# A change to a kernel

A Trainium2 kernel in Tile. Each change is traced through the code before it is run; then its result is given, and at the end why.

## The inputs

From the reference program:

~~~python
D_MODEL = 1024
BATCH = 1
SEQ = 512
DEPTH = 1
MEM_LEN = 256
POOL_WINDOWS = (2, 4, 8, 16)
POOL_GROUPS = 4
POOL_GROUP_DIM = D_MODEL // 8
POOL_DIM = POOL_GROUPS * POOL_GROUP_DIM
MLA_HEADS = 8
QK_NOPE_DIM = 128
QK_ROPE_DIM = 64
V_HEAD_DIM = 128
Q_LORA_RANK = 384
KV_LORA_RANK = 256
MLA_V_DIM = MLA_HEADS * V_HEAD_DIM
ROPE_THETA = 10000.0
Q_BLOCK = 128
XATTN_HEADS = 4
XATTN_HEAD_DIM = 128
XATTN_DIM = XATTN_HEADS * XATTN_HEAD_DIM
N_BRANCHES = 3
IN_SPLIT_SIZES = (POOL_DIM, Q_LORA_RANK, KV_LORA_RANK, QK_ROPE_DIM, XATTN_DIM, N_BRANCHES * D_MODEL)
D_IN = sum(IN_SPLIT_SIZES)
N_GROUPS = 4
EXPERTS_PER_GROUP = 8
N_EXPERTS = N_GROUPS * EXPERTS_PER_GROUP
TOP_K = 2
D_EXPERT = D_MODEL // 4
MOE_BLOCK = 128
RMS_EPS = 1e-6
NEG_INF = -1e30
kernel_name = "hybrid_pool_mla_memxattn_hmoe"
~~~

The reference program's inputs, by name, type and shape:

~~~text
x: float32 [1, 512, 1024]
mem: float32 [1, 256, 1024]
positions: int32 [1, 512]
mix_norm_g: float32 [1, 1024]
w_in: float32 [1, 1024, 4800]
gate_b: float32 [1, 3, 1024]
q_norm_g: float32 [1, 384]
w_uq: float32 [1, 384, 1536]
kv_norm_g: float32 [1, 256]
w_uk: float32 [1, 256, 1024]
w_uv: float32 [1, 256, 1024]
pool_w: float32 [1, 4, 128, 128]
pool_scale: float32 [1, 512]
mem_norm_g: float32 [1, 1024]
w_mem_kv: float32 [1, 1024, 1024]
w_br_pool: float32 [1, 512, 1024]
w_br_mla: float32 [1, 1024, 1024]
w_br_mem: float32 [1, 512, 1024]
w_out: float32 [1, 1024, 1024]
ffn_norm_g: float32 [1, 1024]
w_router_group: float32 [1, 1024, 4]
b_router_group: float32 [1, 4]
w_router_expert: float32 [1, 1024, 32]
b_router_expert: float32 [1, 32]
w_gate_e: float32 [1, 32, 1024, 256]
w_up_e: float32 [1, 32, 1024, 256]
w_down_e: float32 [1, 32, 256, 1024]
final_norm_g: float32 [1024]
~~~

## The kernel

This version passes the check below.

~~~python
from contextlib import ExitStack
import numpy as np
import concourse.bass as bass
import concourse.tile as tile
from concourse import mybir
from concourse._compat import with_exitstack
F32 = mybir.dt.float32
F32R = mybir.dt.float32r
BF16 = mybir.dt.bfloat16
I32 = mybir.dt.int32
AF = mybir.ActivationFunctionType
OP = mybir.AluOpType
AX = mybir.AxisListType.X
PSUM = bass.MemoryType.PSUM
DRAM = bass.MemoryType.DRAM
T = 512
D = 1024
MEM = 256
KD = 8
HEADS = 8
XHEADS = 4
WINDOWS = (2, 4, 8, 16)
NG = 4
EPG = 8
NE = 32
DE = 256
CAP = 64
EPS = 1e-6
NEG = -1e30
C_IDENT, C_ONES, C_IOTA1, C_TOKS, C_IO4, C_IO32 = 0, 128, 256, 320, 448, 452
C_TOKID, C_TILE, C_INVF, C_SGN, C_CNT, C_END = 484, 488, 492, 493, 494, 558
B_IDENT, B_ONES, B_MASK, B_TRI = 0, 128, 256, 384
P_MIX, P_MEM, P_Q, P_KV, P_PS, P_GB, P_FFN, P_END = 0, 8, 16, 19, 21, 25, 49, 57
@with_exitstack
def trunk_and_moe(ctx, tc, a, out):
    nc = tc.nc
    v, s, g, pe = nc.vector, nc.scalar, nc.gpsimd, nc.tensor
    def pool(name, **kw):
        return tc.tile_pool(name=name, bufs=1, reuse_waits="tile", **kw)
    opened = []
    class Scope:
        def __init__(self, name, **kw):
            self.cm = pool(name, **kw)
            self.p = self.cm.__enter__()
            opened.append(self)
        def close(self):
            self.cm.__exit__(None, None, None)
            opened.remove(self)
    cst = Scope("cst").p
    U = Scope("u").p
    G2s = Scope("g2")
    G2 = G2s.p
    G1s = Scope("g1", side="right")
    G1 = G1s.p
    dram = Scope("dram", space=DRAM).p
    PAs = Scope("pa", space=PSUM)
    PA = PAs.p
    n = [0]
    def nm(b):
        n[0] += 1
        return f"{b}{n[0]}"
    def ut(dt=F32, shape=(128, 512)):
        return U.tile(list(shape), dt, tag="u", name=nm("u"), bufs=25)
    def gt(dt=F32, shape=(128, 512)):
        return G1.tile(list(shape), dt, tag="g", name=nm("g"), bufs=36)
    def mt(dt=F32, shape=(128, 512)):
        return G2.tile(list(shape), dt, tag="m", name=nm("m"), bufs=6)
    def rt(dt=F32, shape=(128, 1024)):
        return U.tile(list(shape), dt, tag="r", name=nm("r"), bufs=3)
    def bank(p, tag, bufs, shape=(128, 512)):
        return p.tile(list(shape), F32, tag=tag, name=nm(tag), bufs=bufs)
    def mmb():
        return bank(PA, "mm", 4)
    K = cst.tile([128, C_END], F32, name="K")
    PR = cst.tile([128, P_END], F32, name="PR")
    KB = cst.tile([128, 512], BF16, name="KB")
    ident = K[:, C_IDENT:C_IDENT + 128]
    ones = K[:, C_ONES:C_ONES + 128]
    eps = cst.tile([128, 1], F32, name="eps")
    wr = cst.tile([128, KD, 36], F32, name="wr")
    brb = cst.tile([128, 36], F32, name="brb")
    sync = nc.sync
    def sub_lo(lo, x, hi, eng):
        eng.tensor_tensor(lo, x, hi.bitcast(F32), op=OP.subtract)
    def split(hi, lo, x, eng=None, scale=None):
        if scale is None:
            s.copy(hi, x)
            sub_lo(lo, x, hi, eng or v)
        else:
            s.activation(hi, x, AF.Copy, scale=scale)
            v.scalar_tensor_tensor(lo, x, scale, hi.bitcast(F32), op0=OP.mult, op1=OP.subtract)
    def rsqrt(dst, ms, inv):
        s.activation(dst, ms, AF.Sqrt, bias=eps[:, 0:1], scale=inv)
        v.reciprocal(dst, dst)
    chunks = [("w_in", c, 1024) for c in range(6)]
    chunks += [("w_in", c, 1024) for c in range(6, 10)]
    chunks += [("w_mk", c, 1024) for c in range(4)] + [("w_mv", c, 1024) for c in range(4)]
    chunks += [("w_in", c, 1024) for c in range(10, 14)]
    chunks += [("w_in", 14 + b * 8 + d, 1024) for b in (1, 0, 2) for d in range(KD)]
    chunks += [("w_bpm", d, 1024) for d in range(KD)]
    chunks += [("w_r_", 0, 384), ("w_v", 0, 512), ("w_qk", 0, 640)]
    for h in range(HEADS):
        if h + 1 < HEADS:
            chunks.append(("w_qk", h + 1, 640))
        if h < 6:
            chunks.append(("w_v", (h + 1) // 2, 512) if h % 2 else ("w_r_", h // 2 + 1, 384))
    chunks += [("w_bl", d, 1024) for d in range(KD)] + [("w_o", d, 1024) for d in range(KD)]
    LD = 3
    class Stream:
        raw, done, at = {}, {}, 0
        nload = nsplit = 0
        def load(self, upto):
            while self.nload < min(upto, len(chunks)):
                name, i, cols = chunks[self.nload]
                r = rt()
                sync.dma_start(r[:, :cols], a[name][i])
                self.raw[self.nload] = r
                self.nload += 1
        def split(self, upto):
            while self.nsplit < min(upto, len(chunks)):
                c = self.nsplit
                self.load(c + 1)
                cols = chunks[c][2]
                r = self.raw.pop(c)
                hi = G2.tile([128, 1024], F32R, tag="wh", name=nm("wh"), bufs=3)
                lo = G2.tile([128, 1024], F32R, tag="wl", name=nm("wl"), bufs=3)
                s.copy(hi[:, :cols], r[:, :cols])
                name = chunks[c][0]
                on_v = name in ("w_bl", "w_o") or c < 2 or (name in ("w_mk", "w_mv") and c % 2)
                sub_lo(lo[:, :cols], r[:, :cols], hi[:, :cols], v if on_v else g)
                self.done[c] = (hi, lo)
                self.nsplit += 1
        def use(self, name, i, ahead=2):
            c = self.at
            assert chunks[c][:2] == (name, i), (chunks[c], name, i)
            self.at += 1
            self.split(c + 1 + ahead)
            self.load(self.nsplit + LD)
            return self.done.pop(c)
    WS = Stream()
    def mm3(ps, terms, start=True, stop=True):
        m = len(terms)
        for i, (lh, ll, rh, rl) in enumerate(terms):
            pe.matmul(ps, lhsT=lh, rhs=rh, start=start and i == 0, stop=False)
            pe.matmul(ps, lhsT=lh, rhs=rl, start=False, stop=False)
        for i, (lh, ll, rh, rl) in enumerate(terms):
            pe.matmul(ps, lhsT=ll, rhs=rh, start=False, stop=stop and i == m - 1)
    def kterms(w, rhs, n=KD, base=0):
        return [(w[0][:, (base + k) * 128:(base + k + 1) * 128], w[1][:, (base + k) * 128:(base + k + 1) * 128], rhs[k][0], rhs[k][1])
                for k in range(n)]
    late = []
    def defer(n, f):
        late.append([n, f])
    def tick():
        for e in late:
            e[0] -= 1
        for e in [e for e in late if e[0] <= 0]:
            late.remove(e)
            e[1]()
    order = tc.manual_schedule()
    order.__enter__()
    sync.dma_start(PR, a["params"])
    g.memset(eps, EPS)
    xs, acc, acc2 = [], None, None
    sqs = []
    for k in range(KD):
        xr = mt()
        sync.dma_start(xr, a["xT"][:, k])
        if k == 0:
            WS.load(1)
        if k == 4:
            WS.load(2)
        h, l = ut(F32R), ut(F32R)
        gk = PR[:, P_MIX + k:P_MIX + k + 1]
        split(h, l, xr, scale=gk)
        if k == 0:
            WS.split(1)
        xs.append((h, l))
        sq = gt()
        if k % 2:
            s.activation(sq, xr, AF.Square)
            if acc is None:
                acc = sq
            else:
                v.tensor_tensor(acc, acc, sq, op=OP.add)
        else:
            g.tensor_tensor(sq, xr, xr, op=OP.mult)
            if acc2 is None:
                acc2 = sq
            else:
                sqs.append(sq)
    sync.dma_start(K, a["consts"])
    for sq in sqs:
        v.tensor_tensor(acc2, acc2, sq, op=OP.add)
    v.tensor_tensor(acc, acc, acc2, op=OP.add)
    rx = gt()
    def unit(name, i, rhs):
        w = WS.use(name, i)
        ps = mmb()
        mm3(ps, kterms(w, rhs))
        tick()
        return ps
    def inproj(c):
        return unit("w_in", c, xs)
    def scaled(ps, alloc, eng=None):
        z = alloc()
        v.tensor_tensor(z, ps, rx, op=OP.mult)
        return z
    def squared(z):
        q = gt()
        s.activation(q, z, AF.Square)
        return q
    def latent_norm(sq):
        ps = mmb()
        for i, q in enumerate(sq):
            pe.matmul(ps, lhsT=ones, rhs=q, start=i == 0, stop=i == len(sq) - 1)
        r = gt()
        rsqrt(r, ps, 1.0 / (128 * len(sq)))
        return r
    def latent_end(zs, r, gcol, res):
        for i, z in enumerate(zs):
            v.scalar_tensor_tensor(z, z, PR[:, gcol + i:gcol + i + 1], r, op0=OP.mult, op1=OP.mult)
            h, l = gt(F32R), gt(F32R)
            split(h, l, z, g)
            res.append((h, l))
    ms = []
    macc = [None]
    def mem_prep(k2):
        mr = mrs[k2]
        h, l = ut(F32R, (128, 2, MEM)), ut(F32R, (128, 2, MEM))
        for j in range(2):
            split(h[:, j], l[:, j], mr[:, j], scale=PR[:, P_MEM + 2 * k2 + j:P_MEM + 2 * k2 + j + 1])
            ms.append((h[:, j], l[:, j]))
        sq = gt()
        s.activation(sq, mr.rearrange("p a b -> p (a b)"), AF.Square)
        if macc[0] is None:
            macc[0] = sq
        else:
            g.tensor_tensor(macc[0], macc[0], sq, op=OP.add)
    mrs = []
    for k2 in range(4):
        mrs.append(gt(F32, (128, 2, MEM)))
    p0 = inproj(0)
    for k2 in range(4):
        sync.dma_start(mrs[k2], a["memT"][:, 2 * k2:2 * k2 + 2])
    pwr = gt()
    sync.dma_start(pwr, a["pool_w"])
    p1 = inproj(1)
    ps = mmb()
    pe.matmul(ps, lhsT=ones, rhs=acc, start=True, stop=True)
    rsqrt(rx, ps, 1.0 / D)
    sync.dma_start(wr, a["w_r"])
    sync.dma_start(brb, a["b_r"].broadcast_to([128, 36]))
    kb, pos, ang = gt(), gt(I32), gt()
    sync.dma_start(kb, a["consts_b"])
    sync.dma_start(pos, a["positions"].broadcast_to([128, T]))
    s.copy(KB, kb)
    v.tensor_copy(ang, pos)
    v.tensor_scalar(ang, ang, K[:, C_INVF:C_INVF + 1], None, op0=OP.mult)
    ckv, cq = [], []
    p2 = inproj(2)
    zk = [scaled(p0, gt), scaled(p1, gt)]
    sk = [squared(z) for z in zk]
    p3 = inproj(3)
    mem_prep(0)
    zq = [scaled(p2, gt)]
    sq_ = [squared(zq[0])]
    p4 = inproj(4)
    mem_prep(1)
    zq.append(scaled(p3, gt))
    sq_.append(squared(zq[1]))
    rk = latent_norm(sk)
    p5 = inproj(5)
    zq.append(scaled(p4, gt))
    sq_.append(squared(zq[2]))
    latent_end(zk, rk, P_KV, ckv)
    yp = [None] * 4
    pw = gt(F32R), gt(F32R)
    split(*pw, pwr, g)
    kr = None
    rm = gt()
    rmp = cst.tile([128, 2], F32, name="rmp")
    for gi, w in enumerate(WINDOWS):
        pu = inproj(6 + gi)
        if gi == 0:
            kr = scaled(p5, gt)
            rq = latent_norm(sq_)
            mem_prep(2)
        if gi == 1:
            mem_prep(3)
        u = scaled(pu, mt)
        if gi == 3:
            st = mmb()
            pe.matmul(st[:, :MEM], lhsT=ones, rhs=macc[0][:, :MEM], start=True, stop=True)
            s.activation(rm[:, :MEM], st[:, :MEM], AF.Sqrt, bias=eps[:, 0:1], scale=1.0 / D)
            st = mmb()
            for j in range(2):
                pe.matmul(st[:, j:j + 1], lhsT=macc[0][:, j * 128:(j + 1) * 128], rhs=ones[:, 0:1], start=True, stop=True)
            rsqrt(rmp, st[:, 0:2], 1.0 / D)
            v.reciprocal(rm[:, :MEM], rm[:, :MEM])
        cur = u
        d = 1
        while d < w:
            nx = mt()
            v.tensor_tensor(nx[:, d:], cur[:, d:], cur[:, :T - d], op=OP.add)
            v.tensor_copy(nx[:, :d], cur[:, :d])
            cur = nx
            d *= 2
        e = w - 1
        v.tensor_tensor(cur[:, :e], cur[:, :e], K[:, C_CNT + 16 * gi:C_CNT + 16 * gi + e], op=OP.mult)
        v.scalar_tensor_tensor(cur, cur, 1.0 / w, u, op0=OP.mult, op1=OP.subtract)
        h, l = mt(F32R), mt(F32R)
        split(h, l, cur, g)
        def mix(gi=gi, h=h, l=l):
            ps = mmb()
            sl = slice(gi * 128, (gi + 1) * 128)
            mm3(ps, [(pw[0][:, sl], pw[1][:, sl], h, l)])
            yh, yl = gt(F32R), gt(F32R)
            split(yh, yl, ps, scale=PR[:, P_PS + gi:P_PS + gi + 1])
            yp[gi] = (yh, yl)
        defer(2, mix)
        if gi == 1:
            latent_end(zq, rq, P_Q, cq)
        if gi == 2:
            g.tensor_tensor(macc[0][:, :MEM], macc[0][:, :MEM], macc[0][:, MEM:], op=OP.add)
    km = []
    for h_ in range(XHEADS):
        w = WS.use("w_mk", h_)
        ps = mmb()
        mm3(ps[:, :MEM], kterms(w, ms))
        tick()
        t = mt()
        v.tensor_tensor(t[:, :MEM], ps[:, :MEM], rm[:, :MEM], op=OP.mult)
        kk = gt(F32R)
        split(kk[:, :MEM], kk[:, MEM:], t[:, :MEM])
        km.append(kk)
    vps = [mmb(), mmb()]
    for c in range(4):
        w = WS.use("w_mv", c)
        for j in range(2):
            js = slice(j * 128, (j + 1) * 128)
            mm3(vps[j], [(ms[2 * c + i][0][:, js], ms[2 * c + i][1][:, js], w[0][:, i * 512:(i + 1) * 512], w[1][:, i * 512:(i + 1) * 512])
                         for i in range(2)], start=c == 0, stop=c == 3)
    vm = []
    for j in range(2):
        h, l = gt(F32R), gt(F32R)
        split(h, l, vps[j], scale=rmp[:, j:j + 1])
        vm.append((h, l))
    xq = []
    for h_ in range(XHEADS):
        z = scaled(inproj(10 + h_), mt)
        h, l = ut(F32R), ut(F32R)
        split(h, l, z, scale=128.0 ** -0.5)
        xq.append((h, l))
    def softmax(S, w):
        st4 = cst.tile([128, 4], F32, tag="st4", name=nm("st4"), bufs=6)
        v.reduce_max(st4[:, 0:1], S[:, :w], axis=AX, negate=True)
        P = mt()
        s.activation(P[:, :w], S[:, :w], AF.Exp, bias=st4[:, 0:1], accum_out=st4[:, 1:2])
        def finish():
            v.reciprocal(st4[:, 2:3], st4[:, 1:2])
            v.tensor_scalar(P[:, :w], P[:, :w], st4[:, 2:3], None, op0=OP.mult)
        return P, finish
    def ptile():
        return G2.tile([128, 1664], F32R, tag="pt", name=nm("pt"), bufs=2)
    G1big = cst.tile([128, KD, T], F32, tag="acc", name="g1big", bufs=1)
    gates = [[None] * KD for _ in range(3)]
    gext = []
    def gate_alloc(b, d):
        if b == 1:
            return G1big[:, d]
        if b == 0 or d == 0:
            return ut()
        if d <= 5:
            return gt()
        if not gext:
            gext.append(ptile())
        return gext[0][:, (d - 6) * 512:(d - 5) * 512].bitcast(F32)
    sig = []
    def gate_units():
        for b in (1, 0, 2):
            for d in range(KD):
                w = WS.use("w_in", 14 + b * 8 + d)
                ps = mmb()
                tm = kterms(w, xs)
                for k, (lh, ll, rh, rl) in enumerate(tm):
                    pe.matmul(ps, lhsT=lh, rhs=rh, start=k == 0, stop=False)
                    pe.matmul(ps, lhsT=lh, rhs=rl, start=False, stop=False)
                    if k == 5:
                        yield
                for k, (lh, ll, rh, rl) in enumerate(tm):
                    pe.matmul(ps, lhsT=ll, rhs=rh, start=False, stop=k == KD - 1)
                t = gate_alloc(b, d)
                v.tensor_tensor(t, ps, rx, op=OP.mult)
                gates[b][d] = t
                c = P_GB + b * 8 + d
                f = (lambda t=t, c=c: s.activation(t, t, AF.Sigmoid, bias=PR[:, c:c + 1]))
                if sig is not None and mem_busy[0]:
                    sig.append(f)
                else:
                    f()
                yield
    mem_busy = [True]
    GU = gate_units()
    def fill():
        next(GU, None)
        tick()
    ym = []
    for h_ in range(XHEADS):
        qh, ql = xq[h_]
        ph, pl = ptile(), ptile()
        Ps = []
        for i in range(4):
            S = bank(PA, "s", 2)
            qs = slice(i * 128, (i + 1) * 128)
            mm3(S[:, :MEM], [(qh[:, qs], ql[:, qs], km[h_][:, :MEM], km[h_][:, MEM:])])
            P, fin = softmax(S, MEM)
            Ps.append(P)
            defer(1, fin)
            if i % 2:
                fill()
        for i in range(4):
            qs = slice(i * 128, (i + 1) * 128)
            tp = bank(PA, "tp", 2, (128, 4, 128))
            for j in range(2):
                pe.transpose(tp[:, j], Ps[i][:, j * 128:(j + 1) * 128], ident)
            dh = ph[:, :1024].rearrange("p (j q) -> p j q", j=2)[:, :, qs]
            dl = pl[:, :1024].rearrange("p (j q) -> p j q", j=2)[:, :, qs]
            split(dh, dl, tp[:, 0:2])
            if i % 2:
                fill()
        ps = mmb()
        hs = slice(h_ * 128, (h_ + 1) * 128)
        mm3(ps, [(vm[j][0][:, hs], vm[j][1][:, hs], ph[:, j * T:(j + 1) * T], pl[:, j * T:(j + 1) * T]) for j in range(2)])
        h, l = gt(F32R), gt(F32R)
        split(h, l, ps)
        ym.append((h, l))
        fill()
    sgn = K[:, C_SGN:C_SGN + 1]
    TWO_PI = 2.0 * np.pi
    c1 = 6.28125
    c2 = 2029.0 / 2 ** 20
    c3 = float(TWO_PI - c1 - c2)
    MAGIC = 12582912.0
    PI_LO = 3.1415925
    def table(quarter):
        t, m = gt(), mt()
        v.tensor_scalar(m, ang, 1.0 / TWO_PI, 0.25 * quarter, op0=OP.mult, op1=OP.add)
        v.tensor_scalar(m, m, MAGIC, -MAGIC, op0=OP.add, op1=OP.add)
        v.scalar_tensor_tensor(t, m, -c1, ang, op0=OP.mult, op1=OP.add)
        v.scalar_tensor_tensor(t, m, -c2, t, op0=OP.mult, op1=OP.add)
        v.scalar_tensor_tensor(t, m, -c3, t, op0=OP.mult, op1=OP.add)
        v.tensor_scalar(t, t, float(np.pi / 2) * quarter, PI_LO, op0=OP.add, op1=OP.min)
        v.tensor_scalar(t, t, -PI_LO, None, op0=OP.max)
        return t
    def swap(src):
        b = mt()
        for q in range(4):
            o = (q ^ 1) * 32
            s.copy(b[q * 32:(q + 1) * 32], src[o:o + 32])
        return b
    cos = table(1)
    fill()
    sin = table(0)
    fill()
    s.activation(cos, cos, AF.Sin)
    s.activation(sin, sin, AF.Sin)
    v.tensor_scalar(sin, sin, sgn, None, op0=OP.mult)
    b = swap(kr)
    v.tensor_tensor(kr, kr, cos, op=OP.mult)
    v.tensor_tensor(b, b, sin, op=OP.mult)
    v.tensor_tensor(kr, kr, b, op=OP.add)
    K2, kl = gt(F32R), gt(F32R)
    split(K2, kl, kr)
    mem_busy[0] = False
    for f in sig:
        f()
    for _ in GU:
        tick()
    part = gates[0]
    for d in range(KD):
        w = WS.use("w_bpm", d)
        res = []
        for j, y in enumerate((yp, ym)):
            ps = mmb()
            mm3(ps, kterms(w, y, 4, 4 * j))
            res.append(ps)
        v.tensor_tensor(part[d], res[0], part[d], op=OP.mult)
        v.tensor_tensor(gates[2][d], res[1], gates[2][d], op=OP.mult)
        g.tensor_tensor(part[d], part[d], gates[2][d], op=OP.add)
        gates[2][d] = None
    scale = 192.0 ** -0.5
    Q2, V, QK, PT, yb = {}, {}, {}, {}, [None] * HEADS
    def proj_r(p):
        w = WS.use("w_r_", p)
        ps = mmb()
        mm3(ps, kterms(w, cq, 3))
        x, b = mt(), swap(ps)
        v.tensor_tensor(x, ps, cos, op=OP.mult)
        g.tensor_tensor(b, b, sin, op=OP.mult)
        g.tensor_tensor(x, x, b, op=OP.add)
        Q2[p] = [gt(F32R), gt(F32R)]
        def rest():
            A, B = Q2[p]
            s.activation(A[0:64], x[0:64], AF.Copy, scale=scale)
            s.activation(B[64:128], x[64:128], AF.Copy, scale=scale)
            v.scalar_tensor_tensor(A[64:128], x[0:64], scale, A[0:64].bitcast(F32), op0=OP.mult, op1=OP.subtract)
            v.scalar_tensor_tensor(B[0:64], x[64:128], scale, B[64:128].bitcast(F32), op0=OP.mult, op1=OP.subtract)
        defer(3, rest)
    def proj_v(p, half, w):
        if half == 0:
            V[p] = []
        ps = mmb().rearrange("p (a b) -> p a b", a=2)
        for i in range(2):
            ts_ = slice((2 * half + i) * 128, (2 * half + i + 1) * 128)
            mm3(ps[:, i], [(ckv[k][0][:, ts_], ckv[k][1][:, ts_], w[0][:, k * 256:(k + 1) * 256], w[1][:, k * 256:(k + 1) * 256])
                           for k in range(2)])
        h, l = ut(F32R, (128, 2, 256)), ut(F32R, (128, 2, 256))
        split(h, l, ps)
        V[p] += [(h[:, 0], l[:, 0]), (h[:, 1], l[:, 1])]
    def proj_q(h_):
        w = WS.use("w_qk", h_)
        ps = mmb()
        mm3(ps, kterms(w, cq, 3))
        qh, ql = ut(F32R), ut(F32R)
        split(qh, ql, ps, scale=scale)
        QK[h_] = [qh, ql, w]
    def proj_k(h_):
        w = QK[h_].pop()
        ps = mmb()
        mm3(ps, kterms(w, ckv, 2, 3))
        kh, kl_ = ut(F32R), ut(F32R)
        split(kh, kl_, ps)
        QK[h_] += [kh, kl_]
    def scores(h_, i):
        qh, ql, kh, kl_ = QK[h_]
        A = Q2[h_ // 2][h_ % 2]
        rb = slice((h_ % 2) * 64, (h_ % 2) * 64 + 64)
        w = (i + 1) * 128
        qs = slice(i * 128, w)
        S = bank(PA, "s", 2)
        mm3(S[:, :w], [(qh[:, qs], ql[:, qs], kh[:, :w], kl_[:, :w])], stop=False)
        pe.matmul(S[:, :w], lhsT=A[:, qs], rhs=K2[:, :w], start=False, stop=False)
        pe.matmul(S[:, :w], lhsT=A[rb, qs], rhs=kl[rb, :w], start=False, stop=False)
        pe.matmul(S[:, i * 128:w], lhsT=KB[:, 0:128], rhs=KB[:, B_MASK:B_MASK + 128], start=False, stop=True)
        P, fin = softmax(S, w)
        PT[h_, i] = P
        defer(1, fin)
    def trans(h_, i):
        P = PT.pop((h_, i))
        if i == 3:
            PT[h_] = (ptile(), ptile())
        ph, pl = PT[h_]
        tp = bank(PA, "tp", 2, (128, 4, 128))
        for j in range(i + 1):
            pe.transpose(tp[:, j], P[:, j * 128:(j + 1) * 128], ident)
        split(score_blocks(ph, i), score_blocks(pl, i), tp[:, :i + 1])
    def mix_v(h_):
        ph, pl = PT.pop(h_)
        vv = V[h_ // 2]
        ps = mmb()
        hs = slice((h_ % 2) * 128, (h_ % 2) * 128 + 128)
        for j in range(4):
            o, wd_ = 512 * j, T - j * 128
            mm3(ps[:, j * 128:], [(vv[j][0][:, hs], vv[j][1][:, hs], ph[:, o:o + wd_], pl[:, o:o + wd_])], start=j == 0, stop=j == 3)
        h, l = gt(F32R), gt(F32R)
        split(h, l, ps)
        yb[h_] = (h, l)
    proj_r(0)
    tick()
    w = WS.use("w_v", 0)
    proj_v(0, 0, w)
    tick()
    proj_v(0, 1, w)
    tick()
    proj_q(0)
    tick()
    proj_k(0)
    tick()
    bl = {}
    def lat(d, ks, stop=False):
        if d not in bl:
            bl[d] = (WS.use("w_bl", d, max(2 - d, 0) if d < 3 else 2), mmb())
        w, ps = bl[d]
        tm = [(w[0][:, k * 128:(k + 1) * 128], w[1][:, k * 128:(k + 1) * 128], yb[k][0], yb[k][1]) for k in ks]
        mm3(ps, tm, start=ks[0] == 0, stop=stop)
    for h_ in range(HEADS):
        last = h_ == HEADS - 1
        scores(h_, 3)
        tick()
        if h_:
            trans(h_ - 1, 0)
        if last:
            lat(0, [0, 1, 2, 3])
        else:
            proj_q(h_ + 1)
        tick()
        if h_:
            mix_v(h_ - 1)
            tick()
        scores(h_, 2)
        tick()
        if last:
            lat(0, [4, 5])
        else:
            proj_k(h_ + 1)
        tick()
        trans(h_, 3)
        scores(h_, 1)
        tick()
        if last:
            lat(0, [6])
            lat(1, [0, 1])
        elif h_ < 6:
            p = h_ // 2 + 1
            if h_ % 2:
                w = WS.use("w_v", p)
                proj_v(p, 0, w)
            else:
                proj_r(p)
        tick()
        trans(h_, 2)
        scores(h_, 0)
        tick()
        if last:
            lat(1, [2, 3, 4])
        elif h_ < 6 and h_ % 2:
            proj_v(p, 1, w)
        tick()
        trans(h_, 1)
    tick()
    lat(1, [5, 6])
    trans(7, 0)
    lat(2, [0, 1, 2])
    mix_v(7)
    lat(2, [3, 4, 5, 6])
    merged = []
    mx = []
    def merge(d):
        ps = bl[d][1]
        t = mt()
        v.tensor_tensor(t, ps, G1big[:, d], op=OP.mult)
        v.tensor_tensor(t, t, part[d], op=OP.add)
        if d < 4:
            h, l = ut(F32R), ut(F32R)
        elif d == 4:
            h, l = ut(F32R), mt(F32R)
        else:
            if not mx:
                mx.extend([ptile(), ptile()])
            h, l = (e[:, (d - 5) * 512:(d - 4) * 512] for e in mx)
        split(h, l, t, v if d == KD - 1 else g)
        merged.append((h, l))
    for d in range(3):
        lat(d, [7], stop=True)
        if d == 0:
            WS.split(WS.at + 1)
        merge(d)
    for d in range(3, KD):
        lat(d, list(range(KD)), stop=True)
        merge(d)
    G1s.close()
    W1 = Scope("w1", side="right").p
    W = {}
    def load_expert(e):
        p, q, b = (W1, "a", 3) if e % 5 < 3 else (W2, "b", 2)
        gu = p.tile([128, KD, 2 * DE], F32, tag="gu" + q, name=nm("gu"), bufs=b)
        wd = p.tile([128, 2, D], F32, tag="wd" + q, name=nm("wd"), bufs=b)
        sync.dma_start(gu, a["w_e"][e, :, 0:4096].rearrange("p (k f) -> p k f", k=KD))
        sync.dma_start(wd, a["w_e"][e, :, 4096:6144].rearrange("p (k f) -> p k f", k=2))
        W[e] = (gu, wd)
    X2 = []
    ssum = None
    def o_unit(d, ks):
        if d not in bl:
            bl[d] = (WS.use("w_o", d), (mmb() if d < 2 else bank(PB, "mm", 2)))
        w, ps = bl[d]
        tm = kterms(w, merged)
        if ks == 0:
            for k in range(5):
                pe.matmul(ps, lhsT=tm[k][0], rhs=tm[k][2], start=k == 0, stop=False)
                pe.matmul(ps, lhsT=tm[k][0], rhs=tm[k][3], start=False, stop=False)
        else:
            for k in range(5, KD):
                pe.matmul(ps, lhsT=tm[k][0], rhs=tm[k][2], start=False, stop=False)
                pe.matmul(ps, lhsT=tm[k][0], rhs=tm[k][3], start=False, stop=False)
            for k in range(KD):
                pe.matmul(ps, lhsT=tm[k][1], rhs=tm[k][2], start=False, stop=k == KD - 1)
    def o_post(d, xr, xg):
        for t in range(4):
            pe.matmul(lgs[t][:, 0:36], lhsT=xg[:, t * 128:(t + 1) * 128], rhs=wr[:, d], start=d == 0, stop=d == KD - 1)
        tp = bank(PB, "tr", 2, (128, 4, 128))
        for t in range(4):
            pe.transpose(tp[:, t], xg[:, t * 128:(t + 1) * 128], ident)
        h, l = ut(F32R, (128, 4, 128)), ut(F32R, (128, 4, 128))
        split(h, l, tp)
        X2.append((h, l))
        tp = bank(PB, "tr", 2, (128, 4, 128))
        for t in range(4):
            pe.transpose(tp[:, t], xr[:, t * 128:(t + 1) * 128], ident)
        s.copy(ACC[:, :, d], tp)
    bl.clear()
    ACC = cst.tile([128, 4, KD, 128], F32, tag="acc", name="ACC", bufs=1)
    PAs.close()
    PBs = Scope("pb", space=PSUM)
    PB = PBs.p
    mmb = lambda: bank(PB, "mm", 2)
    lgs = [bank(PB, "lg", 4, (128, 64)) for _ in range(4)]
    pend = None
    for d in range(KD):
        xr = mt()
        sync.dma_start(xr, a["xT"][:, d])
        o_unit(d, 0)
        if pend:
            o_post(*pend)
        o_unit(d, 1)
        v.tensor_tensor(xr, bl[d][1], xr, op=OP.add)
        xg = mt()
        s.activation(xg, xr, AF.Copy, scale=PR[:, P_FFN + d:P_FFN + d + 1])
        sq = mt()
        if d == KD - 1:
            s.activation(sq, xr, AF.Square)
        else:
            g.tensor_tensor(sq, xr, xr, op=OP.mult)
        if ssum is None:
            ssum = sq
        else:
            (v if d == KD - 1 else g).tensor_tensor(ssum, ssum, sq, op=OP.add)
        pend = (d, xr, xg)
        if 1 <= d <= 3:
            load_expert(d - 1)
    o_post(*pend)
    st = mmb()
    for t in range(4):
        pe.matmul(st[:, t:t + 1], lhsT=ssum[:, t * 128:(t + 1) * 128], rhs=ones[:, 0:1], start=True, stop=True)
    G2s.close()
    W2 = Scope("w2").p
    load_expert(3)
    load_expert(4)
    r2 = cst.tile([128, 4], F32, name="r2")
    rsqrt(r2, st[:, 0:4], 1.0 / D)
    R1 = ut(F32, (128, 4, 128))
    L = R1[:, :, 0:36]
    for t in range(4):
        v.scalar_tensor_tensor(L[:, t], lgs[t][:, 0:36], r2[:, t:t + 1], brb, op0=OP.mult, op1=OP.add)
    sm = cst.tile([128, 16, 4], F32, name="sm")
    def bc(x, *shape):
        while len(x.shape) < len(shape):
            x = x.unsqueeze(len(x.shape))
        return x.broadcast_to(list(shape))
    def row(c, w):
        return K[:, c:c + w].unsqueeze(1).broadcast_to([128, 4, w])
    def first_max(dst, x, tmp, mx, ix, c, w):
        v.tensor_reduce(mx, x, axis=AX, op=OP.max)
        v.tensor_tensor(tmp, x, bc(mx, 128, 4, w), op=OP.is_equal)
        v.scalar_tensor_tensor(tmp, tmp, -100.0, row(c, w), op0=OP.mult, op1=OP.add)
        v.tensor_reduce(ix, tmp, axis=AX, op=OP.min)
        v.tensor_tensor(dst, tmp, bc(ix, 128, 4, w), op=OP.is_equal)
    R2 = ut(F32, (128, 4, 128))
    Lg = L[:, :, 0:4]
    og = R2[:, :, 0:4]
    tg = R2[:, :, 4:8]
    first_max(og, Lg, tg, sm[:, 0], sm[:, 1], C_IO4, 4)
    pen = R2[:, :, 8:12]
    v.tensor_scalar(pen, og, -1.0, 1e30, op0=OP.add, op1=OP.mult)
    Le = R2[:, :, 32:64]
    v.tensor_tensor(Le.rearrange("p t (a b) -> p t a b", a=4), L[:, :, 4:36].rearrange("p t (a b) -> p t a b", a=4),
                    pen.unsqueeze(3).broadcast_to([128, 4, 4, 8]), op=OP.add)
    A1 = R2[:, :, 64:96]
    A2 = R2[:, :, 96:128]
    t32 = R1[:, :, 64:96]
    first_max(A1, Le, t32, sm[:, 2], sm[:, 3], C_IO32, 32)
    v.scalar_tensor_tensor(Le, A1, NEG, Le, op0=OP.mult, op1=OP.add)
    first_max(A2, Le, t32, sm[:, 4], sm[:, 5], C_IO32, 32)
    Ab = ut(BF16, (128, 4, 32))
    v.tensor_tensor(Ab, A1, A2, op=OP.add)
    cps = bank(PB, "mm", 2, (128, 4, 32))
    for t in range(4):
        for j in range(t):
            pe.matmul(cps[:, t], lhsT=KB[:, B_ONES:B_ONES + 128], rhs=Ab[:, j], start=j == 0, stop=False)
        pe.matmul(cps[:, t], lhsT=KB[:, B_TRI:B_TRI + 128], rhs=Ab[:, t], start=t == 0, stop=True)
    code = cst.tile([128, 4, NE], F32, name="code")
    v.scalar_tensor_tensor(code, cps, 1.0, Ab, op0=OP.add, op1=OP.mult)
    t4 = R1[:, :, 36:40]
    v.tensor_tensor(t4, Lg, bc(sm[:, 0], 128, 4, 4), op=OP.subtract)
    s.activation(t4, t4, AF.Exp)
    v.tensor_reduce(sm[:, 6], t4, axis=AX, op=OP.add)
    v.tensor_tensor(sm[:, 7], sm[:, 4], sm[:, 2], op=OP.subtract)
    s.activation(sm[:, 8], sm[:, 7], AF.Exp)
    v.scalar_tensor_tensor(sm[:, 9], sm[:, 8], 1.0, sm[:, 6], op0=OP.add, op1=OP.mult)
    v.reciprocal(sm[:, 10], sm[:, 9])
    v.tensor_tensor(sm[:, 11], sm[:, 10], sm[:, 8], op=OP.mult)
    Wd = R1[:, :, 96:128]
    v.tensor_tensor(t32, A1, bc(sm[:, 10], 128, 4, 32), op=OP.mult)
    v.tensor_tensor(Wd, A2, bc(sm[:, 11], 128, 4, 32), op=OP.mult)
    v.tensor_tensor(Wd, Wd, t32, op=OP.add)
    tok = K[:, C_TOKID:C_TOKID + 4]
    INF = cst.tile([128, 4, NE // 2, 8], F32R, name="INF")
    def pairs(x):
        return x.rearrange("p t (a b) -> p t a b", b=2)
    v.tensor_copy(INF[:, :, :, 0:2], pairs(Wd))
    v.tensor_tensor(INF[:, :, :, 2:4], pairs(Wd), INF[:, :, :, 0:2].bitcast(F32), op=OP.subtract)
    v.tensor_copy(INF[:, :, :, 4], bc(r2, 128, 4, 16))
    v.tensor_tensor(INF[:, :, :, 5], bc(r2, 128, 4, 16), INF[:, :, :, 4].bitcast(F32), op=OP.subtract)
    v.tensor_copy(INF[:, :, :, 6], bc(tok, 128, 4, 16))
    v.tensor_copy(INF[:, :, :, 7], bc(tok, 128, 4, 16))
    mps = bank(PB, "mm", 2, (128, 32))
    for t in range(4):
        pe.matmul(mps, lhsT=KB[:, B_ONES:B_ONES + 128], rhs=Ab[:, t], start=t == 0, stop=t == 3)
    v.reduce_max(sm[:, 13, 0:1], mps, axis=AX)
    flag = cst.tile([128, 1], I32, name="flag")
    v.tensor_scalar(flag, sm[:, 13, 0:1], float(CAP), None, op0=OP.is_gt)
    PBs.close()
    PC = Scope("pc", space=PSUM).p
    iota = K[:, C_IOTA1:C_IOTA1 + CAP].unsqueeze(1).unsqueeze(1)
    toks = K[:, C_TOKS:C_TOKS + 128].unsqueeze(1).broadcast_to([128, 4, 128])
    HALF = (slice(0, CAP), slice(CAP, 2 * CAP))
    class Group:
        def __init__(self, cd, npair):
            self.cd, self.w, self.xe = cd, npair * 128, []
            self.per = 512 // self.w
        def onehot(self):
            self.P = rt(F32R, (128, 4, self.w))
            ne = self.w // CAP
            v.tensor_tensor(self.P.rearrange("p t (a b) -> p t a b", b=CAP), iota.broadcast_to([128, 4, ne, CAP]),
                            self.cd.unsqueeze(3).broadcast_to([128, 4, ne, CAP]), op=OP.is_equal)
        def gather(self, k):
            j = k % self.per
            if j == 0:
                self.ps = bank(PC, "xe", 2, (128, self.per, self.w))
            h, l = X2[k]
            for t in range(4):
                pe.matmul(self.ps[:, j], lhsT=h[:, t], rhs=self.P[:, t], start=t == 0, stop=False)
                pe.matmul(self.ps[:, j], lhsT=l[:, t], rhs=self.P[:, t], start=False, stop=t == 3)
            if j == self.per - 1:
                x = ut(F32, (128, self.per, self.w))
                s.copy(x, self.ps)
                self.xe.append(x)
    class Pair:
        def __init__(self, grp, i, inf, wts=None):
            self.grp, self.o, self.inf, self.wts = grp, i * 128, inf, wts
        def info(self):
            ips = bank(PC, "cb", 2, (128, 8))
            for t in range(4):
                pe.matmul(ips, lhsT=self.grp.P[:, t, self.o:self.o + 128], rhs=self.inf[:, t], start=t == 0, stop=t == 3)
            it = cst.tile([128, 12], F32, tag="it", name=nm("it"), bufs=4)
            v.tensor_copy(it[:, 0:8], ips)
            v.tensor_tensor(it[:, 8:9], it[:, 4:5], it[:, 5:6], op=OP.add)
            for b, r in enumerate(HALF):
                v.tensor_tensor(it[r, 9:10], it[r, b:b + 1], it[r, b + 2:b + 3], op=OP.add)
            self.it, self.rs, self.wt = it, it[:, 8:9], it[:, 9:10]
        def where(self):
            tk = cst.tile([128, 4], F32, tag="tk", name=nm("tk"), bufs=2)
            v.tensor_scalar(tk, K[:, C_TILE:C_TILE + 4], self.it[:, 6:7], -1.0, op0=OP.subtract, op1=OP.mult)
            self.PT = ut(F32R, (128, 4, 128))
            v.tensor_tensor(self.PT, toks, tk.unsqueeze(2).broadcast_to([128, 4, 128]), op=OP.is_equal)
        def x(self, k, r):
            g_ = self.grp
            return g_.xe[k // g_.per][:, k % g_.per, self.o + r.start:self.o + r.stop]
        def up(self):
            gu = bank(PC, "gu", 1)
            for k in range(KD):
                for b, r in enumerate(HALF):
                    pe.matmul(gu[r], lhsT=self.x(k, r), rhs=self.wts[b][0][:, k], start=k == 0, stop=k == KD - 1)
            self.a = ut()
            s.activation(self.a[:, 0:256], gu[:, 0:256], AF.Silu, scale=self.rs)
            v.scalar_tensor_tensor(self.a[:, 0:256], gu[:, 256:512], self.rs, self.a[:, 0:256], op0=OP.mult, op1=OP.mult)
        def turn(self):
            tp = bank(PC, "at", 1, (128, 2, 128))
            for j in range(2):
                pe.transpose(tp[:, j], self.a[:, j * 128:(j + 1) * 128], ident)
            self.aT = self.a[:, 256:512].rearrange("p (a b) -> p a b", a=2)
            s.copy(self.aT, tp)
        def down(self):
            ys = []
            for hf in range(2):
                y = bank(PC, "y", 2)
                for k in range(2):
                    for b, r in enumerate(HALF):
                        pe.matmul(y[r], lhsT=self.aT[:, k, r], rhs=self.wts[b][1][:, k, hf * 512:(hf + 1) * 512], start=k == 0, stop=k == 1)
                ys.append(y)
            wt = self.wt
            self.y = rt(F32R), rt(F32R)
            for hf in range(2):
                hs = slice(hf * 512, (hf + 1) * 512)
                s.activation(self.y[0][:, hs], ys[hf], AF.Copy, scale=wt)
                v.scalar_tensor_tensor(self.y[1][:, hs], ys[hf], wt, self.y[0][:, hs].bitcast(F32), op0=OP.mult, op1=OP.subtract)
        def combine(self, i):
            t, hs = i // 2, slice((i % 2) * 512, (i % 2) * 512 + 512)
            cb = bank(PC, "cb", 2)
            pe.matmul(cb, lhsT=self.PT[:, t], rhs=self.y[0][:, hs], start=True, stop=False)
            pe.matmul(cb, lhsT=self.PT[:, t], rhs=self.y[1][:, hs], start=False, stop=True)
            dst = ACC[:, t].rearrange("p a b -> p (a b)")[:, hs]
            v.tensor_tensor(dst, dst, cb, op=OP.add)
    NP = NE // 2
    GP = [Group(code[:, :, 4 * q:4 * q + 4], 2) for q in range(NP // 2)]
    PP = [Pair(GP[p // 2], p % 2, INF[:, :, p]) for p in range(NP)]
    GP[0].onehot()
    for k in range(KD):
        GP[0].gather(k)
        if k == 1:
            PP[0].info()
            PP[1].info()
    PP[0].where()
    for p, q in enumerate(PP):
        q.wts = [W.pop(2 * p), W.pop(2 * p + 1)]
        ng = GP[p // 2 + 1] if p < NP - 2 else None
        if ng and p % 2 == 0:
            ng.onehot()
        q.up()
        for i in range(4):
            if p:
                PP[p - 1].combine(2 * i)
                PP[p - 1].combine(2 * i + 1)
            if ng:
                ng.gather(4 * (p % 2) + i)
            if i == 1:
                q.turn()
                if p + 1 < NP:
                    PP[p + 1].where()
        if ng and p % 2 == 0:
            PP[p + 2].info()
            PP[p + 3].info()
        q.down()
        for e in (2 * p + 5, 2 * p + 6):
            if e < NE:
                load_expert(e)
    for i in range(8):
        PP[-1].combine(i)
    order.__exit__(None, None, None)
    with tc.If(nc.values_load(flag[0:1, 0:1], min_val=0, max_val=1) > 0):
        cdd = dram.tile([NP, 128, 4, 2], F32, name="cdd")
        ind = dram.tile([NP, 128, 4, 8], F32, name="ind")
        for t in range(4):
            nc.sync.dma_start(cdd[:, :, t].rearrange("a p b -> p a b"), pairs(code)[:, t])
            nc.sync.dma_start(ind[:, :, t].rearrange("a p b -> p a b"), INF[:, t].bitcast(F32))
        with tc.For_i(0, NP, 1) as p:
            cd = ut(F32, (128, 4, 2))
            nc.sync.dma_start(cd, cdd[bass.ds(p, 1)].rearrange("a p t b -> p (a t) b"))
            fr = ut(F32, (128, 4, 8))
            nc.sync.dma_start(fr, ind[bass.ds(p, 1)].rearrange("a p t b -> p (a t) b"))
            inf = ut(F32R, (128, 4, 8))
            v.tensor_copy(inf, fr)
            wts = []
            for b in range(2):
                gu = W1.tile([128, KD, 2 * DE], F32, tag="gua", name=nm("gu"), bufs=3)
                wd = W1.tile([128, 2, D], F32, tag="wda", name=nm("wd"), bufs=3)
                src = a["w_e"].rearrange("(q two) p f -> q two p f", two=2)[bass.ds(p, 1), b].rearrange("a p f -> p (a f)")
                nc.sync.dma_start(gu, src[:, 0:4096].rearrange("p (k f) -> p k f", k=KD))
                nc.sync.dma_start(wd, src[:, 4096:6144].rearrange("p (k f) -> p k f", k=2))
                wts.append((gu, wd))
            with tc.For_i(1, T // CAP, 1):
                v.tensor_scalar(cd, cd, -float(CAP), None, op0=OP.add)
                gq = Group(cd, 1)
                q = Pair(gq, 0, inf, wts)
                gq.onehot()
                q.info()
                q.where()
                for k in range(KD):
                    gq.gather(k)
                q.up()
                q.turn()
                q.down()
                for i in range(8):
                    q.combine(i)
    gf = rt()
    nc.sync.dma_start(gf, a["final_g"].broadcast_to([128, D]))
    fs = cst.tile([128, 8], F32, name="fs")
    for t in range(4):
        x = ACC[:, t].rearrange("p a b -> p (a b)")
        junk = rt()
        s.activation(junk, x, AF.Square, accum_out=fs[:, 2 * t:2 * t + 1])
        rsqrt(fs[:, 2 * t + 1:2 * t + 2], fs[:, 2 * t:2 * t + 1], 1.0 / D)
        v.scalar_tensor_tensor(x, x, fs[:, 2 * t + 1:2 * t + 2], gf, op0=OP.mult, op1=OP.mult)
        nc.sync.dma_start(out[0, t * 128:(t + 1) * 128], x)
    while opened:
        opened[-1].close()
def score_blocks(t, i):
    b = t[:, 128 * i:128 * i + 128]
    return bass.AP(tensor=b.tensor, offset=b.offset, ap=[list(b.ap[0]), [384, i + 1], [1, 128]])
def layout(i):
    f = lambda x: np.ascontiguousarray(x)
    c = np.zeros((128, C_END), np.float32)
    ar = np.arange(128)
    c[:, C_IDENT:C_IDENT + 128] = np.eye(128)
    c[:, C_ONES:C_ONES + 128] = 1.0
    b = np.concatenate([np.eye(128), np.ones((128, 128)), np.where(ar[None, :] > ar[:, None], NEG, 0.0),
                        ar[:, None] < ar[None, :]], axis=1).astype(np.float32)
    c[:, C_IOTA1:C_IOTA1 + CAP] = np.arange(1, CAP + 1)
    c[:, C_TOKS:C_TOKS + 128] = np.arange(128)
    c[:, C_TILE:C_TILE + 4] = 128 * np.arange(4)
    c[:, C_IO4:C_IO4 + 4] = np.arange(4)
    c[:, C_IO32:C_IO32 + 32] = np.arange(32)
    c[:, C_TOKID:C_TOKID + 4] = ar[:, None] + 128 * np.arange(4)
    half = np.arange(0, 64, 2, dtype=np.float32) / np.float32(64)
    invf = np.float32(1.0) / (np.float32(10000.0) ** half).astype(np.float32)
    c[:, C_INVF] = np.tile(invf, 4)
    c[:, C_SGN] = np.tile(np.repeat(np.array([-1.0, 1.0]), 32), 2)
    for gi, w in enumerate(WINDOWS):
        c[:, C_CNT + 16 * gi:C_CNT + 16 * (gi + 1)] = np.float32(w) / np.minimum(np.arange(16) + 1, w).astype(np.float32)
    def cols(x, m):
        return x.reshape(m, 128).T
    p = np.concatenate([cols(i["mix_norm_g"], 8), cols(i["mem_norm_g"], 8), cols(i["q_norm_g"], 3), cols(i["kv_norm_g"], 2),
                        cols(i["pool_scale"], 4), cols(i["gate_b"], 24), cols(i["ffn_norm_g"], 8)], axis=1)
    def ktile(w):
        return w.reshape(-1, 128, w.shape[1]).transpose(1, 0, 2)
    def mtiles(w, m):
        k = w.shape[0] // 128
        return f(w.reshape(k, 128, m, 128).transpose(2, 1, 0, 3).reshape(m, 128, k * 128))
    w = i["w_in"][0]
    rope = w[:, 1152:1216]
    order = np.concatenate([w[:, 896:1152], w[:, 512:896], rope, rope, w[:, 0:512], w[:, 1216:]], axis=1)
    wq = i["w_uq"][0].reshape(3, 128, 4, 2, 192)
    wqn = wq[..., :128].transpose(2, 3, 1, 0, 4).reshape(HEADS, 128, 384)
    wuk = i["w_uk"][0].reshape(2, 128, HEADS, 128).transpose(2, 1, 0, 3).reshape(HEADS, 128, 256)
    wuv = i["w_uv"][0].reshape(2, 128, 4, 256).transpose(2, 1, 0, 3).reshape(4, 128, 512)
    wmk = i["w_mem_kv"][0]
    gu = np.concatenate([i["w_gate_e"][0].reshape(NE, KD, 128, DE), i["w_up_e"][0].reshape(NE, KD, 128, DE)], axis=3)
    gu = gu.transpose(0, 2, 1, 3).reshape(NE, 128, 4096)
    wd = i["w_down_e"][0].reshape(NE, 2, 128, D).transpose(0, 2, 1, 3).reshape(NE, 128, 2048)
    return {
        "consts": c,
        "consts_b": f(b),
        "params": f(p),
        "xT": f(i["x"][0].T.reshape(KD, 128, T).transpose(1, 0, 2)),
        "memT": f(i["mem"][0].T.reshape(KD, 128, MEM).transpose(1, 0, 2)),
        "positions": f(i["positions"].reshape(1, T)),
        "w_in": mtiles(order, 38),
        "pool_w": f(i["pool_w"][0].transpose(1, 0, 2).reshape(128, 512)),
        "w_mk": mtiles(wmk[:, :512], 4),
        "w_mv": f(wmk[:, 512:].reshape(4, 2, 128, 512).transpose(0, 2, 1, 3).reshape(4, 128, 1024)),
        "w_qk": f(np.concatenate([wqn, wuk], axis=2)),
        "w_r_": f(wq[..., 128:].transpose(2, 1, 0, 3, 4).reshape(4, 128, 384)),
        "w_v": f(wuv),
        "w_bpm": f(np.concatenate([mtiles(i["w_br_pool"][0], 8), mtiles(i["w_br_mem"][0], 8)], axis=2)),
        "w_bl": mtiles(i["w_br_mla"][0], 8),
        "w_o": mtiles(i["w_out"][0], 8),
        "w_r": f(np.concatenate([ktile(i["w_router_group"][0]), ktile(i["w_router_expert"][0])], axis=2)),
        "b_r": f(np.concatenate([i["b_router_group"][0], i["b_router_expert"][0]]).reshape(1, 36)),
        "w_e": f(np.concatenate([gu, wd], axis=2)),
        "final_g": f(i["final_norm_g"].reshape(1, D)),
    }
def kernel(**inputs):
    import concourse.bacc as bacc
    from concourse.bass_utils import run_bass_kernel_spmd
    arrays = layout({k: np.asarray(x) for k, x in inputs.items()})
    nc = bacc.Bacc("TRN2", target_bir_lowering=False, num_devices=1)
    aps = {k: nc.dram_tensor(f"in_{k}", x.shape, mybir.dt.from_np(x.dtype), kind="ExternalInput").ap() for k, x in arrays.items()}
    out = nc.dram_tensor("out_0_dram", (1, T, D), F32, kind="ExternalOutput").ap()
    with tile.TileContext(nc) as tc:
        trunk_and_moe(tc, aps, out)
    r = run_bass_kernel_spmd(nc, [{f"in_{k}": x for k, x in arrays.items()}], core_ids=[0])
    return r.results[0]["out_0_dram"]
~~~

## The check

Each version is built for the chip and then run in the instruction-level simulator with its race detector on. The run must end, and the outputs must be finite and agree with the reference within bounds. A version can fail by a data race, a semaphore race, a deadlock, NaN or inf, wrong values, a read of memory that it has not written, or a refusal by the build. The simulator fills memory that was never written with NaN and refuses most reads of bytes that still belong to an earlier tile. Tile gives a tile its slot at its first write; tiles of one tag take their slots in the order in which the code first writes them, while other ready work may be reordered; a deadlock over slots is found when the kernel is built. The race detector takes semaphore waits and drains, with what follows from them, as order. Queue order serves between TensorE's matmuls and transposes, except in the row-tile case below; on another engine it does not order a compute instruction's write after an earlier compute instruction's read, whatever the distance. It also counts as data races, when nothing orders them, two engines on one PSUM bank and 32-partition quadrant, reads included; two matmuls from different row tiles of one tiling mode into one bank and quadrant; and two Pool instructions in which different Q7 cores both read or both write the same 16 partitions, the cores being counted from each operand's start partition. A wait on an engine's compute instruction covers its earlier compute instructions. Most reads of SBUF or PSUM bytes last written under another tensor's name are refused, padding included.

## Change 1, to the kernel above

~~~diff
--- before.py
+++ after.py
@@ -807,9 +807,11 @@
     mps = bank(PB, "mm", 2, (128, 32))
     for t in range(4):
         pe.matmul(mps, lhsT=KB[:, B_ONES:B_ONES + 128], rhs=Ab[:, t], start=t == 0, stop=t == 3)
-    v.reduce_max(sm[:, 13, 0:1], mps, axis=AX)
+    nt = cst.tile([128, NE // 2 + 2], F32, name="nt")
     flag = cst.tile([128, 1], I32, name="flag")
-    v.tensor_scalar(flag, sm[:, 13, 0:1], float(CAP), None, op0=OP.is_gt)
+    v.reduce_max(nt[:, 0:16], mps.rearrange("p (a b) -> p a b", b=2), axis=AX)
+    v.reduce_max(nt[:, 16:17], nt[:, 0:16], axis=AX)
+    v.tensor_scalar(flag, nt[:, 16:17], float(CAP), None, op0=OP.is_gt)
     PBs.close()
     PC = Scope("pc", space=PSUM).p
     iota = K[:, C_IOTA1:C_IOTA1 + CAP].unsqueeze(1).unsqueeze(1)
@@ -902,12 +904,68 @@
             PP[0].info()
             PP[1].info()
     PP[0].where()
+    def overflow():
+        cdd = dram.tile([NP, 128, 4, 2], F32, name="cdd")
+        ind = dram.tile([NP, 128, 4, 8], F32, name="ind")
+        ntd = dram.tile([128, NP], F32, name="ntd")
+        for t in range(4):
+            sync.dma_start(cdd[:, :, t].rearrange("a p b -> p a b"), pairs(code)[:, t])
+            sync.dma_start(ind[:, :, t].rearrange("a p b -> p a b"), INF[:, t].bitcast(F32))
+        sync.dma_start(ntd, nt[:, 0:16])
+        with tc.For_i(0, NP, 1) as p:
+            ct = cst.tile([128, 2], F32, name="ct")
+            sync.dma_start(ct[:, 0:1], ntd[:, bass.ds(p, 1)])
+            more = cst.tile([128, 1], I32, name="more")
+            v.tensor_scalar(more, ct[:, 0:1], float(CAP), None, op0=OP.is_gt)
+            with tc.If(nc.values_load(more[0:1, 0:1], min_val=0, max_val=1) > 0):
+                cd = cst.tile([128, 4, 2], F32, name="cd")
+                fr = cst.tile([128, 4, 8], F32, name="fr")
+                inf = cst.tile([128, 4, 8], F32R, name="inf")
+                sync.dma_start(cd, cdd[bass.ds(p, 1)].rearrange("a p t b -> p (a t) b"))
+                sync.dma_start(fr, ind[bass.ds(p, 1)].rearrange("a p t b -> p (a t) b"))
+                v.tensor_copy(inf, fr)
+                wts = []
+                for b in range(2):
+                    gu = W2.tile([128, KD, 2 * DE], F32, tag="gub", name=nm("gu"), bufs=2)
+                    wd = W2.tile([128, 2, D], F32, tag="wdb", name=nm("wd"), bufs=2)
+                    src = a["w_e"].rearrange("(q two) p f -> q two p f", two=2)[bass.ds(p, 1), b].rearrange("a p f -> p (a f)")
+                    sync.dma_start(gu, src[:, 0:4096].rearrange("p (k f) -> p k f", k=KD))
+                    sync.dma_start(wd, src[:, 4096:6144].rearrange("p (k f) -> p k f", k=2))
+                    wts.append((gu, wd))
+                left = cst.tile([128, 8], F32, name="left")
+                v.tensor_scalar(left[:, 0:7], K[:, C_IOTA1:C_IOTA1 + 7], float(CAP), ct[:, 0:1], op0=OP.mult, op1=OP.is_lt)
+                v.reduce_sum(left[:, 7:8], left[:, 0:7], axis=AX)
+                last = cst.tile([128, 1], I32, name="last")
+                v.tensor_scalar(last, left[:, 7:8], 1.0, None, op0=OP.add)
+                with tc.For_i(1, nc.values_load(last[0:1, 0:1], min_val=2, max_val=8), 1):
+                    v.tensor_scalar(cd, cd, -float(CAP), None, op0=OP.add)
+                    gq = Group(cd, 1)
+                    q = Pair(gq, 0, inf, wts)
+                    gq.onehot()
+                    for k in range(KD):
+                        gq.gather(k)
+                    q.info()
+                    q.where()
+                    q.up()
+                    q.turn()
+                    q.down()
+                    for i in range(8):
+                        q.combine(i)
     for p, q in enumerate(PP):
+        if p == NP - 1:
+            order.__exit__(None, None, None)
+            with tc.If(nc.values_load(flag[0:1, 0:1], min_val=0, max_val=1) > 0):
+                overflow()
+            order = tc.manual_schedule()
+            order.__enter__()
         q.wts = [W.pop(2 * p), W.pop(2 * p + 1)]
         ng = GP[p // 2 + 1] if p < NP - 2 else None
         if ng and p % 2 == 0:
             ng.onehot()
         q.up()
+        if p == NP - 1:
+            gf = W1.tile([128, D], F32, tag="gua", name="gf", bufs=3)
+            sync.dma_start(gf, a["final_g"].broadcast_to([128, D]))
         for i in range(4):
             if p:
                 PP[p - 1].combine(2 * i)
@@ -925,54 +983,17 @@
         for e in (2 * p + 5, 2 * p + 6):
             if e < NE:
                 load_expert(e)
-    for i in range(8):
-        PP[-1].combine(i)
-    order.__exit__(None, None, None)
-    with tc.If(nc.values_load(flag[0:1, 0:1], min_val=0, max_val=1) > 0):
-        cdd = dram.tile([NP, 128, 4, 2], F32, name="cdd")
-        ind = dram.tile([NP, 128, 4, 8], F32, name="ind")
-        for t in range(4):
-            nc.sync.dma_start(cdd[:, :, t].rearrange("a p b -> p a b"), pairs(code)[:, t])
-            nc.sync.dma_start(ind[:, :, t].rearrange("a p b -> p a b"), INF[:, t].bitcast(F32))
-        with tc.For_i(0, NP, 1) as p:
-            cd = ut(F32, (128, 4, 2))
-            nc.sync.dma_start(cd, cdd[bass.ds(p, 1)].rearrange("a p t b -> p (a t) b"))
-            fr = ut(F32, (128, 4, 8))
-            nc.sync.dma_start(fr, ind[bass.ds(p, 1)].rearrange("a p t b -> p (a t) b"))
-            inf = ut(F32R, (128, 4, 8))
-            v.tensor_copy(inf, fr)
-            wts = []
-            for b in range(2):
-                gu = W1.tile([128, KD, 2 * DE], F32, tag="gua", name=nm("gu"), bufs=3)
-                wd = W1.tile([128, 2, D], F32, tag="wda", name=nm("wd"), bufs=3)
-                src = a["w_e"].rearrange("(q two) p f -> q two p f", two=2)[bass.ds(p, 1), b].rearrange("a p f -> p (a f)")
-                nc.sync.dma_start(gu, src[:, 0:4096].rearrange("p (k f) -> p k f", k=KD))
-                nc.sync.dma_start(wd, src[:, 4096:6144].rearrange("p (k f) -> p k f", k=2))
-                wts.append((gu, wd))
-            with tc.For_i(1, T // CAP, 1):
-                v.tensor_scalar(cd, cd, -float(CAP), None, op0=OP.add)
-                gq = Group(cd, 1)
-                q = Pair(gq, 0, inf, wts)
-                gq.onehot()
-                q.info()
-                q.where()
-                for k in range(KD):
-                    gq.gather(k)
-                q.up()
-                q.turn()
-                q.down()
-                for i in range(8):
-                    q.combine(i)
-    gf = rt()
-    nc.sync.dma_start(gf, a["final_g"].broadcast_to([128, D]))
     fs = cst.tile([128, 8], F32, name="fs")
     for t in range(4):
+        PP[-1].combine(2 * t)
+        PP[-1].combine(2 * t + 1)
         x = ACC[:, t].rearrange("p a b -> p (a b)")
         junk = rt()
         s.activation(junk, x, AF.Square, accum_out=fs[:, 2 * t:2 * t + 1])
         rsqrt(fs[:, 2 * t + 1:2 * t + 2], fs[:, 2 * t:2 * t + 1], 1.0 / D)
         v.scalar_tensor_tensor(x, x, fs[:, 2 * t + 1:2 * t + 2], gf, op0=OP.mult, op1=OP.mult)
-        nc.sync.dma_start(out[0, t * 128:(t + 1) * 128], x)
+        sync.dma_start(out[0, t * 128:(t + 1) * 128], x)
+    order.__exit__(None, None, None)
     while opened:
         opened[-1].close()
 def score_blocks(t, i):
~~~

### Trace

**Step 1. Hunks in order.**
- Hunk 1: `sm[:, 13, 0:1]` gives way to `nt` [128, 18] F32 in `cst`. Pair maxima go to columns 0:16, the overall maximum to column 16, and `flag` is computed from it.
- Hunk 2a: a new `overflow()` uses DRAM `cdd`, `ind`, `ntd`; `cst` tiles `ct`, `more`, `cd`, `fr`, `inf`, `left`, `last`; W2 tags `gub`, `wdb`; and, through `Group`/`Pair`, tags `u`, `r`, `it`, `tk` and PSUM `xe`, `cb`, `gu`, `at`, `y`.
- Hunk 2b: at `p == NP - 1` the manual schedule is left, `tc.If(...)` runs `overflow()`, and a new manual schedule is entered. `gf` becomes a `gua` tile of W1.
- Hunk 3: the last pair's combines move into the final norm loop. The old overflow block and the `rt()` for `gf` go.

**Step 2. Flag arithmetic.** `mps` is [128, 32]. The rearrangement gives [128, 16, 2], and reducing the innermost axis gives 16 values in `nt[:, 0:16]`. The second reduce writes column 16. Width 18 covers both. It is a VectorE read of PSUM with one tensor input, which is legal. Every column read later (0:16 by the DMA, 16 by `flag`) is written. Column 17 is never read. This closes.

**Step 3. SBUF space.** The trunk phase is the tight one.
- `cst`: K 2232, PR 228, KB 1024, eps 4, wr 1152, brb 144, rmp 8, st4 96, acc 16384, r2 16, sm 256, code 512, INF 2048, flag 4, it 192, tk 32, fs 32 = 24364.
- U: 25·2048 + 3·4096 = 63488.
- G2: 12288 + 12288 + 12288 + 13312 = 50176.
- G1: 36·2048 = 73728.

The sum is 211756 against about 208 KiB. New: nt 72, ct 8, more 4, cd 32, fr 128, inf 128, left 32, last 4 = 408, giving 212164. Rounding each small tile up to 32 bytes adds 340 to the old tiles and makes the new ones 512, for 212608. It still fits, by about 200 bytes. The MoE phase has W1 at 73728 and W2 at 49152, not above G1 and G2.

**Step 4. Trip counts in `overflow()`.** `left` compares 64·(1..7) with `ct[:, 0:1]`. For a count of 65 one comparison holds, `last` = 2, and the loop 1..2 runs once, handling ranks 65..128. For 512 all seven comparisons hold (448 < 512), so `last` = 8 and there are seven trips. For 64 the inner If is not taken. The bounds 2 and 8 agree. `ct` has its column 0 written by the DMA before either read.

**Step 5. Weight slots.** Does `gub` have two free slots at the insertion? Experts 28 and 29 (e % 5 = 3, 4) are the last in W2 and belong to PP[14], whose `up` and `down` are traced at p = 14. Both are released. Experts 30 and 31 lie in `gua`. The third `gua` slot held expert 27, read at p = 13, so `gf` can take it. This closes.

**Step 6. What is live at the insertion point.** The block sits at the head of trip p = 15. Trip 14 ended with `q.down()`, which executed `self.y = rt(F32R), rt(F32R)` and wrote both halves. Their readers are `PP[p - 1].combine(2 * i)` and `combine(2 * i + 1)` with p = 15, traced after the `If`. So both PP[14].y tiles stay live across the whole block.

Tag `u` (25 slots): X2 holds 16, GP[7].xe holds 4 (w = 256, per = 2), PP[14].PT and PP[15].PT hold 2, for 22 in all. An overflow trip takes xe ×2 (w = 128, per = 4) and PT, giving 25. Then `self.a` needs a slot. Its first write is the Silu activation, which already follows the `gu` matmuls that read xe last, so an xe slot is free by then. Counted by what is live at one time, the `u` tag holds exactly.

**Step 7. Tag `r` (3 slots).** The same question applies: `rt` is `tag="r", bufs=3`.
- Slots A and B: PP[14].y[0] and y[1], last read in trip p = 15.
- Slot C: the third, which GP[7].P no longer holds. P's readers are the gathers at p = 12 and 13 and `info` at the end of p = 12, and PP[13].y was last read in trip p = 14, so it is free.
- Overflow trip: `gq.onehot()` takes C. Gathers and `q.info()` finish with it, and C is released.
- `q.down()`: y[0] is first written by `s.activation(self.y[0][:, hs], ...)` and takes C. y[1] is first written by `v.scalar_tensor_tensor(self.y[1][:, hs], ...)` and needs a further slot.

y[0] cannot give C back. The subtraction producing y[1] reads it, and so does `combine`, where each `cb` accumulates from both. A and B are released only after combines of PP[14], which come after the If block. An If is scheduled as a discrete unit, so those outside matmuls cannot move into it, and they cannot go ahead of it: the `cb` tiles they write come after the block's own `cb` tiles in the order of first writes. y[1] therefore waits on instructions that wait on the block containing y[1].

**Step 8. Could the steady loop share the problem?** At p = 12, PP[11].y holds two slots and GP[7].P the third. PP[12].down needs two, and the eight combines of PP[11] come before `q.down()` in that trip, freeing both. The peak is three. In the old version every combine preceded the overflow block, so P and then two y tiles had all three slots. The new position is what raises demand to four: two held, two wanted. Whether `flag` is ever set at run time is irrelevant, since slots are allotted for the block when it is built.

**Step 9. Remaining places.** PSUM: `xe`, `gu`, `at` and `y` have no live tile at the insertion. `cb` has none either, since PP[14] has not begun combining. Tag `it`: only PP[15].it is still needed out of 4. Overflow additions to ACC commute with PP[14] and PP[15]'s additions except for rounding. In the tail, combines 2t and 2t+1 cover both halves of `ACC[:, t]` before its Square. `junk` takes one `r` slot while PP[15].y holds two, which is three. `gf` is written before its reader.

**Step 10. Weighing.** Arithmetic, space, weights and PSUM close. The `r` tag does not: inside `overflow()` the second `y` tile has no slot that can be released before the block ends. This holds on every schedule and is met while slots are assigned, before any simulation. The expected failure is a slot deadlock reported by the build.

Verdict before the run: it deadlocks (chance of passing: 4 in 100).

### Result

The version deadlocked.

~~~text
DeadlockException: Deadlock detected!
Tile r1350_6746 (needed by I-6656, BassTileConditionalBlock from kernel.py::957) is waiting for a slot of tag 'r' of pool 'u' (bufs=3); only 2 of that tag's slots are held (by r1344_6635, r1345_6636), but this control-flow block can't start until as many are free as its body uses.
If the tiles on a line above must be live at the same time, raise bufs= for their tag or give some of them another tag.
  line 1071, in kernel: with tile.TileContext(nc) as tc:
~~~

## Trying a fix

Step 7 found it: r1344_6635 and r1345_6636 are PP[14].y, held for trip 15's combines; r1350_6746 belongs to the conditional block at line 957. Running PP[14]'s eight combines before that block releases both, leaving all three `r` slots free.

~~~diff
--- before.py
+++ after.py
@@ -954,4 +954,7 @@
     for p, q in enumerate(PP):
         if p == NP - 1:
+            for i in range(8):
+                PP[p - 1].combine(i)
+        if p == NP - 1:
             order.__exit__(None, None, None)
             with tc.If(nc.values_load(flag[0:1, 0:1], min_val=0, max_val=1) > 0):
@@ -968,5 +971,5 @@
             sync.dma_start(gf, a["final_g"].broadcast_to([128, D]))
         for i in range(4):
-            if p:
+            if 0 < p < NP - 1:
                 PP[p - 1].combine(2 * i)
                 PP[p - 1].combine(2 * i + 1)
~~~

The block then needs at most three `r` slots and finds three. PP[14].PT is released too, so tag `u` holds 16 X2 tiles, four xe tiles and PP[15].PT, 21 in all; the block's two xe tiles, PT and a bring it to exactly 25. Both `cb` banks are returned before the block. The remaining risks are that exact fit, the nested loop with a run-time bound, re-entry into the manual schedule and the roughly 200 spare bytes. Chance of passing: 79 in 100.

The patched version passed the check.

The run confirms that moving PP[14]'s eight combines ahead of the block cures the slot deadlock for the check; the patched version was not run on a chip. It does not show how `u` is counted, since 25 slots suffice either way. Given up is the place of those combines after trip 15's `q.up()` and around its `q.turn()` in the traced order. The interleaving of the final norm with PP[15]'s combines stays.

## Why change 1 failed

The deciding rule is in the message: a control-flow block "can't start until as many are free as its body uses". A tile written before the block and read after it, by work that cannot go ahead of the block, therefore counts against its tag for the block's whole length (here PP[14]'s combines first write `cb` tiles after the block's own), and the manual order does not bring the later reader forward. Before the change the block stood after every combine, so no `y` tile was live across it.

On a chip. The build stops while the instructions are being ordered, so no program exists and nothing reaches a chip.

The trace in hindsight. The cause was reached. Step 7 decided it, on the liveness found in step 6. The message puts the wait at the start of the block rather than at the second `y` inside it, by a rule that step 7 did not have; the cycle is the same.

The byte sums of step 3 recount to 212164 and, padded, 212608. The patched version keeps the same new tiles, which settles the space doubt. Step 6's "the `u` tag holds exactly" does not stand at the old position by the message's rule: 22 slots are held there and the body uses four more, 26 against 25; the printed message names only `r`, and the patched version reaches the block with one `u` tile fewer, PP[14].PT.

To carry over. When a control-flow block is placed or moved, count per tag the tiles written before it and still read in it or after it, add the slots its body uses, and compare the sum with `bufs`; the message shows that the block needs them free before it starts.
